# A change to a kernel

A Trainium2 kernel in raw Bass. Each change is traced through the code before it is run; then its result is given, and at the end why.

## The inputs

From the reference program:

~~~python
D_MODEL = 2048
BATCH = 1
SEQ = 512
DEPTH = 1
CHUNK = 64
N_PREV_CHUNKS = 8
BAND = (N_PREV_CHUNKS + 1) * CHUNK
ATTN_HEADS = 8
ATTN_HEAD_DIM = 128
ATTN_WIDTH = ATTN_HEADS * ATTN_HEAD_DIM
REL_CLIP = 128
SSM_WIDTH = D_MODEL // 2
SSM_GROUP = 16
SSM_GROUPS = SSM_WIDTH // SSM_GROUP
SSM_STATE = 64
DT_MIN = 0.001
DT_MAX = 0.1
IN_SPLITS = (ATTN_WIDTH, 2 * ATTN_WIDTH, 3 * ATTN_WIDTH, 3 * ATTN_WIDTH + SSM_WIDTH,
             3 * ATTN_WIDTH + SSM_WIDTH + D_MODEL)
IN_WIDTH = 3 * ATTN_WIDTH + SSM_WIDTH + 2 * D_MODEL
PEER_HEADS = 8
PEER_NKEYS = 128
PEER_EXPERTS = PEER_NKEYS * PEER_NKEYS
PEER_HALF = 128
PEER_QDIM = 2 * PEER_HALF
PEER_TOPK = 16
PEER_BLOCK = 128
PLE_DIM = 256
LN_EPS = 1e-5
kernel_name = "hybrid_chunk_attn_s5_peer_deepnorm"
~~~

The reference program's inputs, by name, type and shape:

~~~text
x: float32 [1, 512, 2048]
p: float32 [1, 1, 512, 256]
ln_in_g: float32 [2048]
ln_in_b: float32 [2048]
w_in: float32 [1, 2048, 8192]
attn_rel_bias: float32 [1, 8, 257]
ssm_lam_re: float32 [1, 64, 64]
ssm_lam_im: float32 [1, 64, 64]
ssm_log_dt: float32 [1, 64]
ssm_b_re: float32 [1, 64, 64, 16]
ssm_b_im: float32 [1, 64, 64, 16]
ssm_c_re: float32 [1, 64, 16, 64]
ssm_c_im: float32 [1, 64, 16, 64]
ssm_d: float32 [1, 64, 16]
w_ssm_glu: float32 [1, 1024, 1024]
w_attn_up: float32 [1, 1024, 2048]
w_ssm_up: float32 [1, 1024, 2048]
w_mix_out: float32 [1, 2048, 2048]
ln1_g: float32 [1, 2048]
ln1_b: float32 [1, 2048]
w_peer_q: float32 [1, 2048, 2048]
peer_sub_keys: float32 [1, 8, 2, 128, 128]
peer_u: float32 [1, 16384, 2048]
peer_v: float32 [1, 16384, 2048]
ple_w_in: float32 [1, 256, 2048]
ple_norm_g: float32 [1, 2048]
ple_w_gate: float32 [1, 2048, 2048]
ln2_g: float32 [1, 2048]
ln2_b: float32 [1, 2048]
~~~

## The kernel

This version passes the check below. Parts that the changes do not touch are left out, as marked.

~~~python
import concourse.bass as bass
import numpy as np
from concourse import mybir
F32 = mybir.dt.float32
F32R = mybir.dt.float32r
U32 = mybir.dt.uint32
ALU = mybir.AluOpType
ACT = mybir.ActivationFunctionType
AX = mybir.AxisListType
P = 128
S = 512
D = 2048
TT = S // P
DC = D // P
# ... lines 15 to 23 left out
RH, NK, TOPK = 8, 128, 16
EB = NK
SB = EB // 4
GATES_AT = 2
U_PLAIN, U_LATE = 16, 12
TD = TT - 1
SD = TD * P
SB_EARLY = HEADS
PAIRS = SB // 2
T_PART, C_PART = TD - 1, 2
# ... lines 34 to 39 left out
          (3, 0): 0, (3, 1): 1, (3, 2): 7}
V_TILES = tuple(T_PART if c == C_PART else TD for c, k in V_SLABS)
V_AT = tuple(sum(V_TILES[:m]) for m in range(9))
# ... lines 43 to 49 stand in the diff
ROWS = 4
PLE = 256
LN2_ORDER = (TD,) + tuple(range(TD))
# ... lines 53 to 56 left out
SL = 2048
HALF = SL // 2
N_IN = 64
# ... lines 60 to 62 left out
N_U, N_V = 128, 128
# ... lines 64 to 68 left out
AT_U = AT_GATE + N_GATE
AT_V = AT_U + N_U
N_SLABS = AT_V + N_V
# ... lines 72 to 77 left out
BLK_V = BLK_U + U_PLAIN + U_LATE
FAST = (N_U - U_PLAIN - U_LATE) // 2
# ... lines 80 to 82 left out
RAW_FAST = AT_U // 2 + U_PLAIN // 2
RAW_LATE = RAW_FAST + FAST_G
RAW_V = RAW_LATE + U_LATE // 2
HI_LATE = 2 * (AT_U + U_PLAIN)
# ... lines 87 to 89 left out
TWO_PI_2 = float(np.round((2 * np.pi - TWO_PI_1) * 2.0**19) / 2.0**19)
TWO_PI_3 = float(2 * np.pi - TWO_PI_1 - TWO_PI_2)
ROUND = 1.5 * 2.0**23
PI_F32 = 3.1415925
def pair_of(q):
    return slice(2 * (q % 2), 2 * (q % 2) + 2)
# ... lines 96 to 112 left out
def build_trunk(nc, x, p_t, vecs, weights, band_ext, lam_re, lam_im, log_dt, b_in, c_in, d_skip,
                keys_t, ple_w, out):
    kb = 1024
    base = 1152
    ring_at, a_at = base, base + 48 * kb
    c_at = a_at + 64 * kb
    k_at = c_at + 32 * kb
    w_at = k_at + 2 * kb
    def sb(name, shape, at, dt=F32):
        return nc.alloc_sbuf_tensor_at(name, shape, dt, offset=int(at))
    def w(name, shape, at_kb, dt=F32):
        return sb(name, shape, w_at + at_kb * kb, dt)
# ... lines 125 to 132 left out
    ident = sb("ident", [P, P], k_at)
# ... lines 134 to 139 left out
    lane = sb("lane", [P, TT], k_at + 1664)
# ... lines 141 to 186 left out
    y2_lo = sb("y2_lo", [P, WC, S], a_at + 48 * kb, F32R)
    res = sb("res", [P, TT, D], a_at)
    emb = sb("emb", [P, TT, D], a_at + 32 * kb)
# ... lines 190 to 203 left out
    mt = [w(f"mt{i}", [P, S], 70 + 2 * i) for i in range(2)]
    top_v = w("top_v", [P, TT, TOPK], 74)
    top_i = w("top_i", [P, TT, TOPK], 74.25, U32)
# ... lines 207 to 212 left out
    b_ln_in = sb("b_ln_in", [P, D], c_at)
    ln_g = sb("ln_g", [P, D], c_at)
    ln_b = sb("ln_b", [P, D], c_at + 8 * kb)
    pw_sb = sb("pw_sb", [P, 2, D], c_at + 16 * kb)
    emb_g = sb("emb_g", [P, D], c_at)
# ... lines 218 to 221 left out
    sel_i = sb("sel_i", [P, TT, P], c_at + 26 * kb)
    sel_j = sb("sel_j", [P, TT, P], c_at + 28 * kb)
# ... lines 224 to 226 left out
    pos = sb("pos", [P, TT, PICKS], c_at + 24 * kb, U32)
    pos_a = sb("pos_a", [P, TT, PICKS], c_at, U32)
    pos_b = sb("pos_b", [P, TT, PICKS], c_at + 2 * kb, U32)
    pos_af = sb("pos_af", [P, TT, PICKS], c_at + 4 * kb)
    pos_bf = sb("pos_bf", [P, TT, PICKS], c_at + 6 * kb)
    eq_a = sb("eq_a", [P, TT, TOPK, TOPK], c_at + 8 * kb)
# ... lines 233 to 242 stand in the diff
             [w("ew_hi10", [P, 4, SD], 24, F32R), w("ew_hi11", [P, 4, SD], 54, F32R)]]
    ew_lo = [[sb(f"ew_lo0{k}", [P, 4, SD], c_at + (6 + 12 * k) * kb, F32R) for k in range(2)],
             [w("ew_lo10", [P, 4, SD], 48, F32R), w("ew_lo11", [P, 4, SD], 60, F32R)]]
    ew = sb("ew", [P, 4, SD], c_at + 24 * kb)
    row = [sb("row0", [P, D], a_at + 56 * kb)] + [w(f"row{i}", [P, D], 8 * (i - 1)) for i in range(1, ROWS)]
    def block_sb(name, at, dt=F32):
        return sb(name, [P, HALF], at, dt)
    x_raw = [sb(f"x_raw{i}", [P, SL], a_at + (48 + 8 * i) * kb) for i in range(2)]
# ... lines 251 to 256 left out
    t_at = [a_at + 48 * kb, a_at, a_at + 16 * kb, a_at + 32 * kb]
# ... lines 258 to 267 left out
    zeros = w("zeros", [P, SD], 66)
    expert_f = w("expert_f", [P, PICKS], 66)
    expert_u = w("expert_u", [P, PICKS], 66.5, U32)
    cell_f = w("cell_f", [P, PICKS], 67)
    cell_u = w("cell_u", [P, PICKS], 67.5, U32)
# ... lines 273 to 285 stand in the diff
    out_banks = [ps[4:8], ps[0:4]]
    gate_banks = [[ps[b] for b in (2, 3, 6, 7)], [ps[b] for b in (0, 1, 4, 5)]]
# ... lines 288 to 290 left out
    def dram(name, shape):
        return nc.dram_tensor(name, shape, F32, kind="Internal").ap()
    h0_d = dram("h0_d", [TT, P, D])
    res_d = dram("res_d", [TT, P, D])
    h12_d = dram("h12_d", [2, P, WC, HN])
    gate_d = dram("gate_d", [2 * DC, P, S])
    u_d = dram("u_d", [P, LC, NC])
    k_d = dram("k_d", [GCH, CB_G, (2 * LC - 1) * GCH])
    act_d = dram("act_d", [SB, P, 4, SD])
# ... lines 300 to 305 stand in the diff
    def sm(name):
        sem[name] = nc.alloc_semaphore(name)
# ... lines 308 to 342 left out
    gate_placed = [sm(f"gate_placed{t}") for t in range(TD)]
    act_stored = [sm("act_stored0"), sm("act_stored1")]
    aux_landed = [sm("aux_landed0"), sm("aux_landed1")]
    ew_made, v_done, v_added = sm("ew_made"), sm("v_done"), sm("v_added")
    ln2_landed, out_stored = sm("ln2_landed"), sm("out_stored")
    branch_made = sm("branch_made")
    rows_laid, tables_made = sm("rows_laid"), sm("tables_made")
    act_landed, row_used = sm("act_landed"), sm("row_used")
    row_landed = [sm(f"row_landed{i}") for i in range(ROWS)]
    part_used = sm("part_used")
    part_landed = [sm(f"part_landed{i}") for i in range(ROWS)]
# ... lines 354 to 379 left out
    with block:
        def lay_rows(queue, sbn, c):
# ... lines 382 to 387 stand in the diff
                sp.wait_ge(lo_made, 2 * n + 1)
                sp.dma_start(raw[slot][:, :], weights[bass.ds(n, 1), :, :].rearrange("a p n -> (a p) n")
# ... lines 390 to 406 left out
            sp.dma_start(band_d, bass.AP(band_ext.tensor, 127, [[384, HEADS], [-1, P], [1, 2 * P]])
                         ).then_inc(band_laid, 16)
            sp.wait_ge(band_laid, 16)
            with sp.Fori(0, HEADS) as i:
                sp.wait_ge(ef_made, i + 1)
                sp.dma_start(c_s[:, :, :, :], c_in[bass.ds(i, 1)].rearrange("a p r q c -> (a p) r q c")
                             ).then_inc(c_landed, 16)
                for b in range(8):
# ... lines 415 to 420 stand in the diff
                        sp.dma_start(band[:, 0:192], bias[:, 0:192]).then_inc(band_landed, 16)
                        sp.dma_start(band[64:P, 192:256], bias[64:P, 192:256]).then_inc(band_landed, 16)
# ... lines 423 to 439 left out
            def row(j):
                return vecs[j:j + 1, :].rearrange("a d -> (a d)").partition_broadcast(P)
# ... lines 442 to 447 left out
            def load_wide(at, i):
                sp.wait_ge(lo_made, 2 * (at + i) + 1)
                sp.dma_start(raw[i % 2][:, :].rearrange("p (s n) -> p s n", s=4),
                             weights[at + i // 4 * 4:at + i // 4 * 4 + 4, :, i % 4 * 512:(i % 4 + 1) * 512
# ... lines 452 to 455 left out
            sp.dma_start(b_ln_in[:, :], row(1)).then_inc(ln_in_landed, 16)
# ... lines 457 to 459 left out
            sp.dma_start(ln_g[:, :], row(2)).then_inc(ln1_landed, 16)
            sp.dma_start(ln_b[:, :], row(3)).then_inc(ln1_landed, 16)
# ... lines 462 to 470 left out
            sp.dma_start(emb_g[:, :], row(4)).then_inc(emb_g_landed, 16)
# ... lines 472 to 478 left out
            for j in range(N_GATE // 2):
# ... lines 480 to 484 left out
                for z in range(4):
                    sp.dma_start(gates_d[bass.ds(4 * j + z, 1)].rearrange("a b p t -> p (a b) t"),
                                 zeros[:, :].unsqueeze(1).to_broadcast([P, 4, SD])).then_inc(zeros_laid, 16)
# ... lines 488 to 490 left out
            for n in range(2, U_PLAIN + 2):
                load_slab(AT_U + n, n % 2)
                if 4 <= n < 10:
                    to, of, stored = saves[n - 4]
                    if n == 4:
                        sp.wait_ge(picks_made, 1)
                    sp.dma_start(to, of).then_inc(stored, 16)
            def load_fast(n, h, i):
                sp.dma_start(fast_raw(h, i)[:, :], weights[bass.ds(n, 1), :, :].rearrange("a p n -> (a p) n")
                             ).then_inc(raw_landed[i] if h == 0 else x_raw_landed[i], 16)
            def load_pair(g, h):
                for i in range(2):
                    sp.wait_ge(prod_lo, 14 * g + 7 * h + 5 + 2 * i)
                    load_fast(AT_U + U_PLAIN + 4 + 4 * g + 2 * h + i, h, i)
            sp.wait_ge(t1_moved, 1)
            for i in range(2):
                load_fast(AT_U + U_PLAIN + 2 + i, 1, i)
# ... lines 508 to 515 left out
            def load_late(n):
                sp.wait_ge(dve_lo_made, n - 2 + 1)
                sp.dma_start(raw[n % 2][:, :],
                             weights[bass.ds(AT_V - U_LATE + n, 1), :, :].rearrange("a p n -> (a p) n")
                             ).then_inc(raw_landed[n % 2], 16)
            def load_aux(sbn, k):
                sp.dma_start(act_in[k][:, :, :], act_d[bass.ds(sbn, 1)].rearrange("a p b t -> (a p) b t")
                             ).then_inc(aux_landed[k], 16)
                sp.dma_start(gate_in[k][:, :, :], gates_d[bass.ds(sbn, 1)].rearrange("a b p t -> p (a b) t")
                             ).then_inc(aux_landed[k], 16)
            load_late(2)
# ... lines 527 to 533 stand in the diff
            load_aux(1, 1)
            sp.wait_ge(res_stored, 16 * TT)
            for t in range(TT):
# ... lines 537 to 547 left out
            def expert_slab(J, m):
                c, k = V_SLABS[m]
                sp.dma_start(raw[m % 2][:, :],
                             weights[bass.ds(AT_V + 8 * J + 4 * k + c, 1), :, :].rearrange("a p n -> (a p) n")
# ... lines 552 to 557 left out
            def expert_pair(J, second, first, follows):
                load_expert_slab(J, 2)
                if second:
                    sp.wait_ge(ew_made, 4 * (J + 1) + 1)
# ... lines 562 to 567 stand in the diff
                if follows:
# ... lines 569 to 580 stand in the diff
                sp.wait_ge(h_ready, 2 * TT - pool_count(2) + nth + 1)
                sp.dma_start(out[t * P:(t + 1) * P, :], res[:, t, :]).then_inc(out_stored, 16)
            sp.wait_ge(out_stored, 16 * TT)
            sp.wait_ge(h0_stored, 16 * TT)
        @block.gpsimd
        def _(pool):
            pool.memset(ident[:, :], 0.0)
            pool.iota(iota[:, :], [[1, P]], base=0, channel_multiplier=0,
                      allow_small_or_imprecise_dtypes=True)
            pool.iota(lane[:, :], [[P, TT]], base=0, channel_multiplier=1,
                      allow_small_or_imprecise_dtypes=True)
            pool.drain()
            pool.affine_select(out=ident[:, :], in_=ident[:, :], compare_op=ALU.not_equal, fill=1.0, base=0,
                               pattern=[[-1, P]], channel_multiplier=1).then_inc(ident_made, 1)
            pool.sem_inc(lo_made, 3)
            for counter, credits in ((evac, 2), (mt_turned, 2), (mt_used, 2), (v_added, V_EACH), (blk_done, 1),
                                     (ef_made, 1), (max_made, 1), (pv_done, 1),
                                     (glu_made, 1), (merged, 1), (ew_made, 1), (v_done, 1), (g_stored[0], 16),
                                     (g_stored[1], 16), (k_stored, 16), (act_stored[0], 16), (act_stored[1], 16),
# ... lines 600 to 629 left out
            def low_part(j, slot):
                for half in range(2):
                    part = slice(half * HALF, (half + 1) * HALF)
                    pool.wait_ge(hi_made, 4 * j + 2 * slot + half + 1)
                    pool.tensor_tensor(wlo[slot][:, part], raw[slot][:, part],
                                       whi[slot][:, part].bitcast(F32), ALU.subtract).then_inc(lo_made, 1)
# ... lines 636 to 660 left out
            f_wide = [R(n).unsqueeze(2).to_broadcast([P, QN, GCH]) for n in ("fr", "fi")]
            half_t1 = t1[:, 0:QN * GCH].rearrange("p (q c) -> p q c", c=GCH)
            half_t2 = t2[:, 0:QN * GCH].rearrange("p (q c) -> p q c", c=GCH)
            low_part(0, 1)
# ... lines 665 to 667 left out
            low_part(1, 0)
# ... lines 669 to 675 left out
            low_part(1, 1)
            def low_parts(first, end):
                with pool.Fori(first, end) as j:
                    for slot in range(2):
                        low_part(j, slot)
            low_parts(2, (AT_U + U_PLAIN) // 2)
            places_d = gates_d.rearrange("a b p t -> (a b p t)").unsqueeze(1)
            pool.wait_ge(places_made, 1)
            pool.wait_ge(zeros_laid, 16 * SB)
            for k in range(PICKS):
                for t in range(TD):
                    if k > 0:
                        pool.wait_ge(gate_placed[t], 16 * k)
                    pool.indirect_dma_start(out=places_d,
                                            out_offset=bass.IndirectOffsetOnAxis(ap=place_u[:, t, k:k + 1], axis=0),
# ... lines 691 to 718 stand in the diff
                if k >= ROWS:
                    pool.wait_ge(row_used, k - ROWS + 1)
                if k > 0:
                    gather_row(k)
                if k >= ROWS:
                    pool.wait_ge(part_used, k - ROWS + 1)
# ... lines 725 to 731 stand in the diff
            copy = ACT.Copy
            def normalise(tiles, first, t, nth=None):
# ... lines 734 to 753 left out
            def first_hi(slot, half):
                act.wait_ge(raw_landed[slot], 16)
                part = slice(half * HALF, (half + 1) * HALF)
                act.activation(whi[slot][:, part], raw[slot][:, part], copy).then_inc(hi_made, 1)
            for t in range(TT):
                std_of(0, t)
                act.wait_ge(rstd_ready, t + 1)
                for part in (slice(0, D),) if t < TD else (slice(512 * n, 512 * (n + 1)) for n in range(4)):
                    act.activation(xt[:, t, part], xt[:, t, part], copy, scale=rstd[:, t:t + 1]).then_inc(x_normed, 1)
# ... lines 763 to 775 left out
            act.wait_ge(x_normed, TD + 4)
            for t in range(TT):
                act.dma_start(h0_d[t], xt[:, t, :]).then_inc(h0_stored, 16)
            def head(i, begins):
# ... lines 780 to 798 left out
                def exps(t):
                    n = (t + 1) * P
                    act.wait_ge(max_made, TT * i + t + 2)
                    act.activation(prob[:, t, 0:n], prob[:, t, 0:n], ACT.Exp, bias=neg_max[:, t:t + 1],
                                   accum_out=row_sum[:, t:t + 1]).then_inc(exp_made, 1)
# ... lines 804 to 866 left out
                act.activation(y_attn[:, bass.ds(i, 1), :], ps_y[:, :].unsqueeze(1), copy).then_inc(branch_made, 1)
# ... lines 868 to 876 left out
            def next_hi(at, j, s, used_sem, used):
# ... lines 878 to 880 left out
                for half in range(2):
                    part = slice(half * HALF, (half + 1) * HALF)
                    act.activation(whi[slot][:, part], raw[slot][:, part], copy).then_inc(hi_made, 1)
# ... lines 884 to 913 left out
            def queries(start, end, more=None):
                with act.Fori(start, end) as j:
                    for s in range(2):
# ... lines 917 to 920 left out
                        act.activation(mt[s][:, :], ps_p[s][:, :], copy).then_inc(evac, 1)
# ... lines 922 to 933 left out
            for t in range(TD):
# ... lines 935 to 937 left out
            normalise_1(TD)
# ... lines 939 to 942 left out
            def squares(o):
                act.drain()
                act.activation(junk[:, :], emb[:, :, :].rearrange("p t d -> p (t d)")[:, bass.ds(o * 1024, 1024)],
                               ACT.Square, accum_out=sq_sum[:, bass.ds(o, 1)]).then_inc(sq_made, 1)
# ... lines 947 to 960 left out
            def expert_hi(slot, landed):
                act.wait_ge(raw_landed[slot], 16 * landed)
                for half in range(2):
                    part = slice(half * HALF, (half + 1) * HALF)
                    act.activation(whi[slot][:, part], raw[slot][:, part], copy).then_inc(hi_made, 1)
            def store_acts(j, s):
                e = 4 * j + s
                act.drain()
                act.dma_start(act_d[bass.ds(j, 1), :, s, :].rearrange("a p t -> (a p) t"),
# ... lines 970 to 979 stand in the diff
                for s in range(4):
                    e = 4 * j + s
# ... lines 982 to 992 left out
            def round_product(k, of):
                act.activation(p_hi[k][:, :], of, copy).then_inc(prod_hi, 1)
# ... lines 995 to 998 left out
            def round_quarter(k, g, h):
                of, i = {0: (0, 0), 4: (1, 0), 5: (3, 1)}[k]
                wait_fast_raw(act, g, h, i)
                act.wait_ge(prod_done, 14 * g + 7 * h + k + 1)
                round_product(k, fast_quarters(h)[of])
            def first_products():
                act.wait_ge(blk_done, BLK_U + U_PLAIN - 1)
                round_quarter(0, 0, 0)
                for k in (2, 1, 3):
                    round_sum(k, 0, 0)
# ... lines 1009 to 1015 stand in the diff
                bank = ps[4:8] if h == 0 else ps[0:4]
                done = 14 * g + 7 * h + 7
# ... lines 1018 to 1038 left out
            def last_out(g, h, lays):
                block_out(1, g, h)
                block_out(0, g, h)
                if lays:
                    for i in range(2):
                        lay_rows(act, U_PLAIN // 4 + g + SB_EARLY, 2 * h + i)
# ... lines 1045 to 1048 left out
            with act.Fori(GATES_AT - 1, U_PLAIN // 4 - 1) as j:
                experts(j)
            experts(U_PLAIN // 4 - 1, True)
            act.wait_ge(blk_done, BLK_U + U_PLAIN)
# ... lines 1053 to 1055 left out
            with act.Fori(1, SB - SB_EARLY - U_PLAIN // 4) as g:
                for h in range(2):
                    fast_pair(g, h)
            fast_pair(SB - SB_EARLY - U_PLAIN // 4, 0)
            fast_pair(SB - SB_EARLY - U_PLAIN // 4, 1, lays=False)
            with act.Fori(SB - SB_EARLY - U_PLAIN // 4 + 1, FAST_G - 1) as g:
# ... lines 1062 to 1066 left out
            with act.Fori(0, U_LATE // 4) as j:
                for s in range(4):
                    n = 4 * j + s
                    act.wait_ge(blk_done, BLK_U + U_PLAIN + n)
                    expert_hi((s + 1) % 2, RAW_LATE + 2 * j + (s + 1) // 2 + 1)
                    expert_out(j + SB - U_LATE // 4, s, BLK_U + U_PLAIN + n, ps_p)
            def expert_pair(J, nxt, last):
                for m in range(7 if last else 8):
# ... lines 1075 to 1077 left out
                    for half in range(2):
                        part = slice(half * HALF, (half + 1) * HALF)
                        act.activation(whi[slot][:, part], raw[slot][:, part], copy).then_inc(hi_made, 1)
# ... lines 1081 to 1094 left out
        def _(pe):
# ... lines 1096 to 1127 left out
            def wide_group(at, g, banks, left_hi, left_lo, ready=None, by_tile=False):
                for i in range(4):
# ... lines 1130 to 1137 left out
                    if by_tile and i == 3:
                        for t in range(TT):
                            for c in range(4):
                                last = chunk(t, c)
                            last.then_inc(tile_done if t < TD else blk_done, 1)
# ... lines 1143 to 1149 left out
            def turn_x(t, c):
                pe.wait_ge(x_normed, t + 1 if t < TD else TD + 1 + c // 4)
# ... lines 1152 to 1168 left out
            for t in range(TT):
                if t == 1:
                    pe.wait_ge(b_rows_landed, 16)
                    pe.transpose(ps[0][:, 0:DC], b_rows[:, :], ident[0:DC, 0:DC]).then_inc(b_turned, 1)
# ... lines 1173 to 1261 left out
            def two_blocks(n, slot, blk, rhs, pieces=False):
                for half in range(2):
# ... lines 1264 to 1268 left out
                    for c in range(WC):
                        if pieces and c % 2 == 0:
                            pe.wait_ge(split_lo_made, c // 2 + 1)
                        part = slice(half * HALF + c * P, half * HALF + (c + 1) * P)
# ... lines 1273 to 1330 left out
            def experts(j, late):
                for s in range(4):
                    e = 4 * j + s
                    pe.wait_ge(evac, EV_U + (U_PLAIN if late else 0) + e + 1)
# ... lines 1335 to 1366 left out
            pe.wait_ge(evac, EV_U + U_PLAIN + 2)
# ... lines 1368 to 1376 left out
            def expert_pair(J, now, first=False, last=False):
# ... lines 1378 to 1397 left out
                for m in range(LAST_SLABS if last else 8):
                    if m == 1:
                        pe.wait_ge(ew_made, 4 * J + 5)
                    if first and m == 2:
                        pe.wait_ge(evac, EV_U + U_PLAIN + U_LATE + 2)
# ... lines 1403 to 1414 left out
        def _(dve):
            def tt(o, a, b, op):
                return dve.tensor_tensor(o, a, b, op)
# ... lines 1418 to 1437 left out
            def turned_lo():
                for t in range(TT):
                    for g in range(4):
                        dve.wait_ge(turn_hi, 4 * t + g + 1)
                        part = slice(4 * g, 4 * g + 4), slice(t * P, (t + 1) * P)
                        tt(h1_lo[:, part[0], part[1]], turn_bank(t, g)[:, :].rearrange("p (c t) -> p c t", c=4),
                           h1_hi[:, part[0], part[1]].bitcast(F32), ALU.subtract).then_inc(turn_lo, 1)
# ... lines 1445 to 1632 left out
            with dve.Fori(0, DC // 2) as j:
                for s in range(2):
# ... lines 1635 to 1644 left out
                    split(up_m[:, :].unsqueeze(1), m_hi[:, at, :], m_lo[:, at, :]).then_inc(merged, 1)
# ... lines 1646 to 1651 left out
            def out_tile(g, t):
                part = res[:, t, 512 * g:512 * (g + 1)]
# ... lines 1654 to 1716 left out
            dve.tensor_scalar(sq_tot[:, :], sq_tot[:, :], 1.0 / D, EPS, ALU.mult, ALU.add).then_inc(ms_ready, 1)
# ... lines 1718 to 1727 left out
            def embed(g, t):
                dve.wait_ge(gate_read, 8 + 4 * g + t + 1)
                at, add = bass.ds(g * 512, 512), emb_add[:, :, :].rearrange("p t n -> p (t n)").unsqueeze(1)
                tt(add, gate_s[t][:, :].unsqueeze(1), emb[:, t:t + 1, at], ALU.mult).then_inc(gate_used, 1)
# ... lines 1732 to 1760 left out
            dve.tensor_scalar(pos_a[:, :, :], pos[:, :, :], 4, None, ALU.logical_shift_right)
            dve.tensor_scalar(pos_b[:, :, :], pos[:, :, :], 15, None, ALU.bitwise_and)
# ... lines 1763 to 1766 left out
            with dve.Fori(0, RH) as j:
                at, one, two = bass.ds(j * TOPK, TOPK), bass.ds(2 * j, 1), bass.ds(2 * j + 1, 1)
                wide = [P, TT, TOPK, TOPK]
                for t in range(TT):
                    for eq, of in ((eq_a, pos_af), (eq_b, pos_bf)):
                        tt(eq[:, t, :, :], iota[:, 0:TOPK].unsqueeze(1).to_broadcast([P, TOPK, TOPK]),
                           of[:, t, at].unsqueeze(2).to_broadcast([P, TOPK, TOPK]), ALU.is_equal)
# ... lines 1774 to 1777 left out
                for eq, sel in ((eq_a, sel_i), (eq_b, sel_j)):
# ... lines 1779 to 1786 left out
            tt(g4, g4, gate_rec[:, :].unsqueeze(2).to_broadcast([P, TT * RH, TOPK]), ALU.mult)
            dve.scalar_tensor_tensor(place_f[:, :, :], sel_i[:, 0:TD, :], float(NK), sel_j[:, 0:TD, :], ALU.mult, ALU.add)
            dve.drain()
            for t in range(TD):
                dve.tensor_scalar(place_f[:, t, :], place_f[:, t, :], float(SD), lane[:, t:t + 1], ALU.mult, ALU.add)
            dve.drain()
            dve.tensor_copy(place_u[:, :, :], place_f[:, :, :]).then_inc(places_made, 1)
            dve.wait_ge(zeros_laid, 16 * SB)
            dve.tensor_copy(gate_p[:, :], sel_g[:, TD, :])
            dve.scalar_tensor_tensor(expert_f[:, :], sel_i[:, TD, :], float(NK), sel_j[:, TD, :], ALU.mult, ALU.add)
            dve.drain()
            dve.tensor_copy(expert_u[:, :], expert_f[:, :])
            dve.tensor_scalar(cell_f[:, :], expert_f[:, :], float(P), lane[:, 0:1], ALU.mult, ALU.add)
# ... lines 1800 to 1823 stand in the diff
            def weighted_lo(nxt, q):
                hi, lo, at = ew_hi[nxt][q // 2], ew_lo[nxt][q // 2], pair_of(q)
# ... lines 1826 to 1829 left out
            def low_part(J, m):
                low_part_of(U_LATE + 8 * J + m, m % 2)
# ... lines 1832 to 1839 left out
            b_11, b_12, b_21, b_22 = ([tile[:, cs, ts].bitcast(F32) for tile in (h1_hi, h1_lo)] for cs, ts in (
                (slice(0, WC), slice(0, HN)), (slice(0, WC), slice(HN, S)), (slice(WC, DC), slice(0, HN)),
                (slice(WC, DC), slice(HN, S))))
# ... lines 1843 to 1864 left out
            def product_lo(k, g, h):
# ... lines 1866 to 1868 left out
                of = {0: a11, 4: a12, 5: a22, 6: a21}[k] if k in (0, 4, 5, 6) else p_sum[k][:, :]
                tt(p_lo[k][:, :], of, p_hi[k][:, :].bitcast(F32), ALU.subtract).then_inc(prod_lo, 1)
# ... lines 1871 to 1927 left out
            dve.wait_ge(blk_done, BLK_U + U_PLAIN - 1)
# ... lines 1929 to 1933 left out
            dve.wait_ge(blk_done, BLK_U + U_PLAIN)
# ... lines 1935 to 1951 left out
            low_part(0, 0)
            dve.wait_ge(res_back, 16 * TT)
            def evacuate(J, c, t, m, done):
                dve.wait_ge(v_done, V_AT[8] * J + V_AT[m] + done + 1)
# ... lines 1956 to 1986 stand in the diff
                if q % 2 == 0:
                    dve.wait_ge(aux_landed[q // 2], 32 * (J + 2))
                weighted(q).then_inc(ew_mul, 1)
            def split_weights(J, nxt, q):
                dve.wait_ge(ew_hi_made, 4 * J + q + 1)
# ... lines 1992 to 2019 stand in the diff
                add_part()
# ... lines 2021 to 2040 stand in the diff
            def stats(c, tiles=range(TD)):
                dve.drain()
                for t in tiles:
                    quarter(res, t, c)
            def centre(t):
                dve.scalar_tensor_tensor(res[:, t, :], res[:, t, :], mv[:, t, 0:1], ln2_g[:, :], ALU.subtract, ALU.mult)
            def finish(t, nth):
                dve.wait_ge(std_ready, 2 * TT + nth + 1)
                dve.reciprocal(rstd[:, t:t + 1], std[:, t:t + 1])
                dve.drain()
# ... lines 2051 to 2064 stand in the diff
            dve.drain()
            for c in range(4):
                quarter(res, TD, c)
            dve.drain()
# ... lines 2069 to 2083 stand in the diff
            evacuate(J, 2, 1, 5, 2)
            low_part(J, 7)
            stats(2, range(T_PART))
# ... lines 2087 to 2091 left out
                variance(t)
            last_quarter(0, 3)
            centre(0)
# ... lines 2095 to 2102 stand in the diff
    return a.reshape(chunks, P, a.shape[1] // P, P).transpose(2, 1, 0, 3)
def _slabs(i):
    order = [b for h in range(HEADS)
             for b in (24 + h, h, 8 + h, 16 + h, 32 + 4 * h, 33 + 4 * h, 34 + 4 * h, 35 + 4 * h)]
    parts = [_blocks(i["w_in"][0], DC)[order].reshape(N_IN, P, SL)]
    glu = _blocks(i["w_ssm_glu"][0], WC).reshape(N_GLU, 2, P, HALF).transpose(0, 2, 1, 3)
    parts.append(glu.reshape(N_GLU, P, SL))
    up = np.stack([_blocks(i["w_attn_up"][0], WC), _blocks(i["w_ssm_up"][0], WC)], 1)
    parts.append(up.transpose(0, 2, 1, 3, 4).reshape(N_UP, P, SL))
    for name in ("w_mix_out", "w_peer_q", "ple_w_gate"):
        parts.append(_blocks(i[name][0], DC).reshape(DC, P, SL))
    parts.append(i["peer_u"][0].reshape(EB, P, DC, P).transpose(0, 3, 2, 1).reshape(N_U, P, SL))
    parts.append(i["peer_v"][0].reshape(SB, 4, P, 4, 512).transpose(0, 3, 2, 1, 4).reshape(N_V, P, SL))
    return np.concatenate(parts, 0)
def _states(a):
    return a.reshape(QN, 2, ST).transpose(1, 2, 0).reshape(P, QN)
def kernel(**inputs):
# ... lines 2120 to 2125 left out
    names = ("ln_in_g", "ln_in_b", "ln1_g", "ln1_b", "ple_norm_g", "ln2_g", "ln2_b")
    arrays = {
        "x": i["x"][0],
        "p_t": i["p"][0, 0].T.reshape(2, P, S).transpose(1, 0, 2),
        "vecs": np.stack([i[n].reshape(D) for n in names]),
        "weights": _slabs(i),
# ... lines 2132 to 2139 left out
        "ple_w": i["ple_w_in"][0].reshape(2, P, D).transpose(1, 0, 2),
# ... lines 2141 to 2144 left out
    out = nc.dram_tensor("out_dram", (S, D), F32, kind="ExternalOutput").ap()
# ... lines 2146 to 2148 left out
~~~

## The check

Each version is built for the chip and then run in the instruction-level simulator with its race detector on. The run must end, and the outputs must be finite and agree with the reference within bounds. A version can fail by a data race, a semaphore race, a deadlock, NaN or inf, wrong values, a read of memory that it has not written, or a refusal by the build. The simulator fills memory that was never written with NaN and refuses most reads of bytes that still belong to an earlier tile.

## Change 1, to the kernel above

~~~diff
--- before.py
+++ after.py
@@ -43,7 +43,8 @@
 V_EVACS = ((0, 0), (0, 1), (0, 2), (1, 0), (1, 1), (1, 2), (3, 2))
 V_EACH = len(V_EVACS)
 EVAC_WAITS = {(0, 0): 5, (0, 1): 6, (1, 0): 7, (1, 1): 8, (1, 2): 9, (3, 2): 11}
-ROW_EXTRA, PART_EXTRA = (1, 3, 5, 7, 9, 11), (2, 4, 6, 8, 10, 12, 13, 14)
+ROW_EXTRA, PART_EXTRA = tuple(range(2, 12)), (1, 3, 5, 7, 9, 11, 13)
+PART_W = 512 + P
 PICKS = RH * TOPK
 TURN_BANKS = 7
 PLE_TURNS = (7, 11, 13, 14)
@@ -233,10 +234,7 @@
     eq_b = sb("eq_b", [P, TT, TOPK, TOPK], c_at + 12 * kb)
     place_f = sb("place_f", [P, TD, PICKS], c_at + 16 * kb)
     place_u = sb("place_u", [P, TD, PICKS], c_at + 18 * kb, U32)
-    row_i, row_a = (sb(f"row_{n}", [P, PICKS], c_at + kb * at, U32) for n, at in (("i", 0), ("a", 0.5)))
-    row_if, row_af = (sb(f"row_{n}", [P, PICKS], c_at + kb * at) for n, at in (("if", 1), ("af", 1.5)))
-    part_f = sb("part_f", [P, PICKS], c_at + 2 * kb)
-    cell_cf = sb("cell_cf", [P, PICKS], c_at + 2.5 * kb)
+    part_f = sb("part_f", [P, PICKS], c_at)
     act_in = [sb(f"act_in{k}", [P, 4, SD], a_at + (32 + 12 * k) * kb) for k in range(2)]
     gate_in = [sb(f"gate_in{k}", [P, 4, SD], a_at + (38 + 12 * k) * kb) for k in range(2)]
     ew_hi = [[sb(f"ew_hi0{k}", [P, 4, SD], c_at + 12 * k * kb, F32R) for k in range(2)],
@@ -273,13 +271,12 @@
     gate_p = w("gate_p", [P, PICKS], 68)
     act_p = w("act_p", [P, PICKS], 68.5)
     gate_c = sb("gate_c", [P, PICKS], k_at + 512)
-    act_c = w("act_c", [P, PICKS], 69.25)
+    w_c = w("w_c", [P, PICKS], 69.25)
     part_u = w("part_u", [P, PICKS], 76.25, U32)
-    cell_cu = sb("cell_cu", [P, PICKS], k_at, U32)
-    part_row = [w("part0", [P, 512], 30), sb("part1", [P, 512], c_at + 30 * kb), w("part2", [P, 512], 74),
-            w("part3", [P, 512], 70)]
-    ln2_g = w("ln2_g", [P, D], 32)
-    ln2_b = w("ln2_b", [P, D], 40)
+    part_row = [w(f"part{i}", [P, PART_W], 32 + 2.5 * i) for i in range(ROWS)]
+    picked = sb("picked", [P, P], c_at + 30 * kb)
+    ln2_g = sb("ln2_g", [P, D], a_at + 56 * kb)
+    ln2_b = w("ln2_b", [P, D], 0)
     ps = [nc.alloc_psum_tensor(f"bank{i}", [P, S], F32) for i in range(8)]
     ps_p, ps_s, ps_t, ps_x, ps_y = ps[0:2], ps[2:4], ps[4:6], ps[6], ps[7]
     ps_u = ps[2:4]
@@ -300,6 +297,7 @@
     gates_d = dram("gates_d", [SB, 4, P, SD])
     act_last_d = dram("act_last_d", [EB, P, P])
     v_rows_d = dram("v_rows_d", [SB, 4, P, 4, 512])
+    parts_d = dram("parts_d", [SB, 4, P, PART_W])
     band_d = dram("band_d", [HEADS, P, 2 * P])
     y_d = dram("y_d", [P, CB_G, NC])
     sem = {}
@@ -382,6 +380,10 @@
             queue.dma_start(v_rows_d[bass.ds(sbn, 1), :, :, c, :].rearrange("a i p n -> p (a i) n"),
                             weights[bass.ds(AT_V + 4 * sbn + c, 1), :, :].rearrange("a p (i n) -> (a p) i n", i=4)
                             ).then_inc(rows_laid, 16)
+        def lay_parts(queue, sbn):
+            queue.dma_start(parts_d[bass.ds(sbn, 1), :, :, 0:512].rearrange("a i p n -> p (a i) n"),
+                            weights[bass.ds(AT_V + 4 * sbn + C_PART, 1), :, :].rearrange("a p (i n) -> (a p) i n", i=4)
+                            ).then_inc(rows_laid, 16)
         @block.sync
         def _(sp):
             def load_slab(n, slot):
@@ -415,6 +417,8 @@
                     load_slab(8 * i + b + 2, b % 2)
                     if b % 2 == 1:
                         lay_rows(sp, i, b // 2)
+                    else:
+                        lay_parts(sp, 4 * i + b // 2)
                     if b == 1:
                         sp.wait_ge(max_made, TT * i + 1)
                         bias = band_d[bass.ds(i, 1)].rearrange("a p n -> (a p) n")
@@ -527,7 +531,7 @@
             for t in range(TD):
                 sp.wait_ge(gate_placed[t], 16 * PICKS)
             for h in range(2):
-                sp.wait_ge(act_stored[h], 32 * 8 + 16)
+                sp.wait_ge(act_stored[h], 48 * 8 + 16)
             sp.wait_ge(prod_done, ALL_PRODUCTS)
             load_aux(0, 0)
             load_late(3)
@@ -562,6 +566,10 @@
                     load_aux(2 * J + 3, 1)
                 for m in range(3, 8):
                     load_expert_slab(J, m)
+                    if m == 4 and not follows:
+                        sp.wait_ge(row_used, PICKS - ROWS + 2)
+                        sp.dma_start(ln2_g[:, :], row(5)).then_inc(ln2_landed, 16)
+                        sp.dma_start(ln2_b[:, :], row(6)).then_inc(ln2_landed, 16)
                 if first:
                     sp.wait_ge(ew_made, 4 * (J + 1) + 3)
                     load_aux(2 * J + 4, 0)
@@ -569,12 +577,10 @@
                     load_expert_slab(J + 1, 0)
                     load_expert_slab(J + 1, 1)
             for h in range(2):
-                sp.wait_ge(act_stored[h], 32 * (EB // 2) + 16)
+                sp.wait_ge(act_stored[h], 48 * (EB // 2) + 16)
             expert_pair(0, False, True, True)
             with sp.Fori(1, PAIRS - 2) as J:
                 expert_pair(J, True, True, True)
-            sp.dma_start(ln2_g[:, :], row(5)).then_inc(ln2_landed, 16)
-            sp.dma_start(ln2_b[:, :], row(6)).then_inc(ln2_landed, 16)
             expert_pair(PAIRS - 2, True, False, True)
             expert_pair(PAIRS - 1, False, False, False)
             for nth, t in enumerate(LN2_ORDER):
@@ -691,28 +697,26 @@
                                             in_=sel_g[:, t, k:k + 1], in_offset=None, compute_op=ALU.add
                                             ).then_inc(gate_placed[t], 16)
             experts_d = v_rows_d.rearrange("a i p c n -> (a i p) (c n)")
-            parts_d = v_rows_d.rearrange("a i p c n -> (a i p c) n")
+            parts = parts_d.rearrange("a i p n -> (a i p) n")
             cells_d = act_last_d.rearrange("a p t -> (a p t)").unsqueeze(1)
-            cells_cd = act_d.rearrange("a p b t -> (a p b t)").unsqueeze(1)
             def gather_act(k):
-                for to, of, cell in ((act_p, cells_d, cell_u), (act_c, cells_cd, cell_cu)):
-                    pool.indirect_dma_start(out=to[:, k:k + 1], out_offset=None, in_=of,
-                                            in_offset=bass.IndirectOffsetOnAxis(ap=cell[:, k:k + 1], axis=0)
-                                            ).then_inc(act_landed, 16)
+                pool.indirect_dma_start(out=act_p[:, k:k + 1], out_offset=None, in_=cells_d,
+                                        in_offset=bass.IndirectOffsetOnAxis(ap=cell_u[:, k:k + 1], axis=0)
+                                        ).then_inc(act_landed, 16)
             def gather_row(k):
                 pool.indirect_dma_start(out=row[k % ROWS][:, :], out_offset=None, in_=experts_d,
                                         in_offset=bass.IndirectOffsetOnAxis(ap=expert_u[:, k:k + 1], axis=0)
                                         ).then_inc(row_landed[k % ROWS], 16)
             def gather_part(k):
-                pool.indirect_dma_start(out=part_row[k % ROWS][:, :], out_offset=None, in_=parts_d,
+                pool.indirect_dma_start(out=part_row[k % ROWS][:, :], out_offset=None, in_=parts,
                                         in_offset=bass.IndirectOffsetOnAxis(ap=part_u[:, k:k + 1], axis=0)
                                         ).then_inc(part_landed[k % ROWS], 16)
             pool.wait_ge(tables_made, 1)
-            pool.wait_ge(rows_laid, 16 * N_V)
+            pool.wait_ge(rows_laid, 16 * (N_V + SB))
             pool.wait_ge(prod_done, ALL_PRODUCTS)
             gather_row(0)
             for h in range(2):
-                pool.wait_ge(act_stored[h], 32 * (EB // 2) + 16)
+                pool.wait_ge(act_stored[h], 48 * (EB // 2) + 16)
             for k in range(8):
                 gather_act(k)
             for k in range(PICKS):
@@ -725,7 +729,7 @@
                 gather_part(k)
                 if k + 8 < PICKS:
                     if k % 8 == 0:
-                        pool.wait_ge(act_landed, 32 * (k + 8))
+                        pool.wait_ge(act_landed, 16 * (k + 8))
                     gather_act(k + 8)
         @block.scalar
         def _(act):
@@ -970,10 +974,12 @@
                               mt[s % 2][:, 0:SD]).then_inc(act_stored[s % 2], 16)
                 act.dma_start(act_last_d[bass.ds(e, 1), :, :].rearrange("a p t -> (a p) t"),
                               mt[s % 2][:, SD:S]).then_inc(act_stored[s % 2], 16)
+                act.dma_start(parts_d[bass.ds(j, 1), s, :, 512:].rearrange("a p t -> (a p) t"),
+                              mt[s % 2][:, T_PART * P:SD]).then_inc(act_stored[s % 2], 16)
             def expert_out(j, s, blk, banks):
                 act.wait_ge(blk_done, blk + 1)
                 act.wait_ge(mt_turned, N_Q + 2)
-                act.wait_ge(act_stored[s % 2], 32 * (2 * j + s // 2) + 16)
+                act.wait_ge(act_stored[s % 2], 48 * (2 * j + s // 2) + 16)
                 act.activation(mt[s % 2][:, :], banks[s % 2][:, :], ACT.Gelu_apprx_tanh).then_inc(evac, 1)
                 store_acts(j, s)
             def experts(j, lasts=False):
@@ -1009,7 +1015,7 @@
                 round_quarter(4, 0, 0)
             def block_out(i, g, h):
                 act.wait_ge(outs_added, 14 * g + 7 * h + (21, 20)[i])
-                act.wait_ge(act_stored[i], 32 * (U_PLAIN // 2 + 2 * g + h) + 16)
+                act.wait_ge(act_stored[i], 48 * (U_PLAIN // 2 + 2 * g + h) + 16)
                 act.activation(mt[i][:, :], (c_1, c_2)[i][:, :], ACT.Gelu_apprx_tanh).then_inc(e_made, 1)
                 store_acts(U_PLAIN // 4 + g, 2 * h + i)
             def fast_pair(g, h, begins=False, ends=False, lays=True):
@@ -1800,24 +1806,9 @@
             dve.drain()
             dve.tensor_copy(cell_u[:, :], cell_f[:, :])
             dve.tensor_copy(gate_c[:, :], sel_g[:, T_PART, :])
-            dve.tensor_copy(row_i[:, :], sel_i[:, T_PART, :])
             dve.scalar_tensor_tensor(part_f[:, :], sel_i[:, T_PART, :], float(NK), sel_j[:, T_PART, :], ALU.mult, ALU.add)
             dve.drain()
-            dve.tensor_scalar(part_f[:, :], part_f[:, :], 4.0, float(C_PART), ALU.mult, ALU.add)
-            dve.tensor_scalar(row_a[:, :], row_i[:, :], 3, None, ALU.bitwise_and)
-            dve.tensor_scalar(row_i[:, :], row_i[:, :], 2, None, ALU.logical_shift_right)
-            dve.drain()
-            dve.tensor_copy(part_u[:, :], part_f[:, :])
-            dve.tensor_copy(row_af[:, :], row_a[:, :])
-            dve.tensor_copy(row_if[:, :], row_i[:, :])
-            dve.drain()
-            dve.scalar_tensor_tensor(cell_cf[:, :], sel_j[:, T_PART, :], 4.0, row_af[:, :], ALU.mult, ALU.add)
-            dve.drain()
-            dve.scalar_tensor_tensor(cell_cf[:, :], row_if[:, :], float(4 * P), cell_cf[:, :], ALU.mult, ALU.add)
-            dve.drain()
-            dve.tensor_scalar(cell_cf[:, :], cell_cf[:, :], float(SD), lane[:, T_PART:T_PART + 1], ALU.mult, ALU.add)
-            dve.drain()
-            dve.tensor_copy(cell_cu[:, :], cell_cf[:, :]).then_inc(tables_made, 1)
+            dve.tensor_copy(part_u[:, :], part_f[:, :]).then_inc(tables_made, 1)
             def weighted(q):
                 at = pair_of(q)
                 return tt(ew[:, at, :], act_in[q // 2][:, at, :], gate_in[q // 2][:, at, :], ALU.mult)
@@ -1956,31 +1947,33 @@
                 at = res[:, t, c * 512:(c + 1) * 512]
                 tt(at, at, ps[V_BANK[c, t]][:, :], ALU.add).then_inc(v_added, 1)
             rows_added, parts_added = [], []
-            def batch_weights(k):
-                if k % 8 == 0 and k == max(len(rows_added), len(parts_added)):
-                    dve.wait_ge(act_landed, 32 * (k + 8))
-                    at = slice(k, k + 8)
-                    tt(act_p[:, at], act_p[:, at], gate_p[:, at], ALU.mult)
-                    tt(act_c[:, at], act_c[:, at], gate_c[:, at], ALU.mult)
             def add_row():
                 k = len(rows_added)
                 if k == PICKS:
                     return
-                batch_weights(k)
+                if k % 8 == 0:
+                    dve.wait_ge(act_landed, 16 * (k + 8))
+                    at = slice(k, k + 8)
+                    tt(act_p[:, at], act_p[:, at], gate_p[:, at], ALU.mult)
                 dve.drain()
                 dve.wait_ge(row_landed[k % ROWS], 16 * (k // ROWS + 1))
                 dve.scalar_tensor_tensor(res[:, TD, :], row[k % ROWS][:, :], act_p[:, k:k + 1], res[:, TD, :],
                                          ALU.mult, ALU.add).then_inc(row_used, 1)
                 rows_added.append(k)
+            def pick_part():
+                k = len(parts_added)
+                if k == PICKS:
+                    return
+                dve.wait_ge(part_landed[k % ROWS], 16 * (k // ROWS + 1))
+                dve.scalar_tensor_tensor(picked[:, :], part_row[k % ROWS][:, 512:], gate_c[:, k:k + 1], ident[:, :],
+                                         ALU.mult, ALU.mult, accum_out=w_c[:, k:k + 1])
             def add_part():
                 k = len(parts_added)
                 if k == PICKS:
                     return
-                batch_weights(k)
-                dve.drain()
-                dve.wait_ge(part_landed[k % ROWS], 16 * (k // ROWS + 1))
+                dve.drain()
                 at = res[:, T_PART, 512 * C_PART:512 * (C_PART + 1)]
-                dve.scalar_tensor_tensor(at, part_row[k % ROWS][:, :], act_c[:, k:k + 1], at, ALU.mult, ALU.add
+                dve.scalar_tensor_tensor(at, part_row[k % ROWS][:, 0:512], w_c[:, k:k + 1], at, ALU.mult, ALU.add
                                          ).then_inc(part_used, 1)
                 parts_added.append(k)
             def make_weights(J, nxt, q):
@@ -1992,28 +1985,38 @@
                 weighted_lo(nxt, q)
             for J in range(PAIRS - 1):
                 nxt = (J + 1) % 2
-                add_row()
+                if J > 0:
+                    add_row()
+                    pick_part()
+                low_part(J, 1)
                 if J > 0:
                     evacuate(J - 1, 3, 2, 7, 3)
-                low_part(J, 1)
-                add_part()
+                    add_part()
                 make_weights(J, nxt, 0)
-                add_row()
+                if J > 0:
+                    add_row()
+                    pick_part()
                 low_part(J, 2)
                 split_weights(J, nxt, 0)
                 evacuate(J, 0, 0, 1, 1)
-                add_part()
+                if J > 0:
+                    add_part()
                 evacuate(J, 0, 1, 1, 2)
-                add_row()
+                if J > 0:
+                    add_row()
+                    pick_part()
                 low_part(J, 3)
-                add_part()
+                if J > 0:
+                    add_part()
                 make_weights(J, nxt, 1)
                 add_row()
+                pick_part()
                 low_part(J, 4)
                 evacuate(J, 0, 2, 1, 3)
                 add_part()
                 split_weights(J, nxt, 1)
                 add_row()
+                pick_part()
                 low_part(J, 5)
                 evacuate(J, 1, 0, 4, 1)
                 make_weights(J, nxt, 2)
@@ -2021,20 +2024,24 @@
                 evacuate(J, 1, 1, 4, 2)
                 add_row()
                 low_part(J, 6)
-                add_part()
                 add_row()
+                pick_part()
                 low_part(J, 7)
                 evacuate(J, 1, 2, 4, 3)
                 split_weights(J, nxt, 2)
                 make_weights(J, nxt, 3)
                 add_part()
                 add_row()
+                pick_part()
                 low_part(J + 1, 0)
                 split_weights(J, nxt, 3)
                 add_part()
+                pick_part()
                 if J in ROW_EXTRA:
                     add_row()
+                add_part()
                 if J in PART_EXTRA:
+                    pick_part()
                     add_part()
                 dve.drain()
             J = PAIRS - 1
@@ -2051,14 +2058,16 @@
                 dve.scalar_tensor_tensor(res[:, t, :], res[:, t, :], rstd[:, t:t + 1], ln2_b[:, :], ALU.mult, ALU.add
                                          ).then_inc(h_ready, 1)
             add_row()
+            pick_part()
+            low_part(J, 1)
             evacuate(J - 1, 3, 2, 7, 3)
-            low_part(J, 1)
-            add_row()
-            for n in range(PICKS - len(parts_added)):
-                add_part()
-            low_part(J, 2)
+            add_part()
             for n in range(PICKS - len(rows_added)):
                 add_row()
+            low_part(J, 2)
+            for n in range(PICKS - len(parts_added)):
+                pick_part()
+                add_part()
             evacuate(J, 0, 0, 1, 1)
             evacuate(J, 0, 1, 1, 2)
             low_part(J, 3)
@@ -2069,15 +2078,15 @@
             variance(TD)
             low_part(J, 4)
             evacuate(J, 0, 2, 1, 3)
+            stats(0)
             dve.wait_ge(ln2_landed, 32)
             centre(TD)
-            stats(0)
             low_part(J, 5)
-            finish(TD, 0)
             evacuate(J, 1, 0, 4, 1)
             evacuate(J, 1, 1, 4, 2)
+            finish(TD, 0)
+            low_part(J, 6)
             quarter(res, T_PART, C_PART)
-            low_part(J, 6)
             evacuate(J, 1, 2, 4, 3)
             stats(1)
             evacuate(J, 2, 0, 5, 1)
@@ -2095,8 +2104,8 @@
             last_quarter(1, 4)
             finish(0, 1)
             centre(1)
+            finish(1, 2)
             last_quarter(2, 6)
-            finish(1, 2)
             centre(2)
             finish(2, 3)
 def _blocks(a, chunks):
~~~

### Trace

1. Hunks in order.
- Constants: `ROW_EXTRA` becomes 2..11 (ten values), `PART_EXTRA` becomes seven odd values, and `PART_W` = 640.
- Buffers: the `row_*` tables, `cell_cf`, `cell_cu` and `act_c` go; `w_c` and `picked` arrive. `part_row` is four [P, 640] tiles at w 32, 34.5, 37, 39.5. `ln2_g` moves onto `row[0]` and `ln2_b` onto `row[1]`.
- DRAM `parts_d` [32, 4, P, 640] is added, with `lay_parts` on `rows_laid`, once for each even b.
- SP: `act_stored` factor 32 becomes 48; the ln2 loads move into the last pair behind `row_used`.
- Pool: one gather per act, `act_landed` at 16 each, parts gathered from `parts_d`.
- ACT: `store_acts` gains a third DMA, and the waits use 48.
- DVE: index tables are cut, `pick_part` is added, and the row and part schedule and the tail are reordered.

2. Who fills `parts_d`? `lay_parts(sp, 4 * i + b // 2)` runs for b = 0, 2, 4, 6 over eight heads, so sbn is 0..31, each once, columns 0:512. `store_acts` writes `parts_d[j, s, :, 512:]`, disjoint columns. Pool waits for `rows_laid` at `16 * (N_V + SB)`, that is 160 DMAs, which are 128 plus 32. It then waits for `act_stored[h]` at `48 * (EB // 2) + 16`: 64 stores of three DMAs plus one credit of 16. Both are full totals, so all of the data has landed before a part is gathered.

3. Is the index right? The rearrange `(a i p)` gives row (4a+i)*128+p. `part_f` = sel_i*128 + sel_j is that number, exact in fp32. A gathered row holds 512 values plus 128 activations by token. `pick_part` multiplies by `gate_c[:, k:k+1]` and `ident` and accumulates; on partition p only token p survives. `cell_cu`, which lay over `ident` at k_at, is gone, so nothing in the diff spoils `ident`.

4. Is `w_c` read stale? `accum_out=w_c[:, k:k+1]` is later read as the scalar of `add_part`, whose first act is `dve.drain()`. That closes the same-engine hazard. `picked` is never read.

5. Space: the parts fill w 32 to 42 KiB, inside the old ln2 span of 32 to 48. `picked` at c_at+30 KiB lies in the old `part1`, past `ew` (24 to 30). `ln2_g` lies on `row0` (a_at+56 KiB) and `ln2_b` on `row1` (w 0). Last uses: row 124 sits in slot 0 and row 125 in slot 1, needing `row_used` of 126. SP waits for `PICKS - ROWS + 2` = 126. No overwrite is left there. This also matches a `row_used` with no credit.

6. `act_landed`: Pool gathers acts 0..7, then waits for 128 before act 8; at k = 8 it waits for 256. Each DVE wait `16 * (k + 8)` covers exactly acts 0..k+7, and Pool waits for the same count before it issues any later act, so no later gather can fill it early. The product over eight columns is followed by a drain.

7. Totals on DVE. With J = 0 the unguarded `add_row` calls number five; J > 0 adds three. Rows: 5 + 14*8 + 10 = 127, and the tail's `add_row` makes 128. Parts: J = 0 has five, counting the printed unchanged `add_part()` between `make_weights(J, nxt, 2)` and `evacuate(J, 1, 1, 4, 2)`; J > 0 has eight. 5 + 112 + 7 = 124, the tail adds one and its loop three. Each pick has its own add. Totals agree, but order is another question.

8. How far may rows run ahead of parts? Pool iteration k is:
`wait row_used k-3; gather_row(k); wait part_used k-3; gather_part(k)`.
So `gather_row(k)` lies behind iteration k-1's wait, `part_used >= k - 4`. DVE's `add_row` for index k waits on `row_landed[k % ROWS]`, so it needs parts_added >= k - 4. The lead (rows minus parts) just before any `add_row` must be at most 4, since DVE itself supplies `part_used` in order.

9. The lead inside one J > 0 trip, starting at d: five pairs go d+1, d. Then comes
`add_row()` / `low_part(J, 6)` / `add_row()`,
where the removed `add_part()` used to stand. The second `add_row` meets lead d+1. Then `add_part` gives d+1, `add_row` d+2, `add_part` d+1. The optional extra row gives d+2, and `add_part` gives d+1 (d without the extra). A part extra takes one more off. The condition is therefore d <= 3 at every trip start.

10. Lead at each trip's start:
- J=1: 0 (5/5). Part extra only, so J=2 starts at -1 (13/14).
- J=3 starts at 0 (22/22), J=4 at 0 (31/31), J=5 at 1, J=6 at 1, J=7 at 2, J=8 at 2.
- J=9 at 3, J=10 at 3 (85/82). In J=10 the second row meets lead 4, allowed, and so does the extra row.
- J=11 starts at 94 rows and 90 parts: lead 4.

The negative side is harmless: part k needs `row_used >= k - 3`, and the lead never falls below -1.

11. J=11 by hand. Five pairs bring 99 rows and 95 parts. `add_row` after `evacuate(J, 1, 1, 4, 2)` is index 99: it needs 95 parts, has 95, and passes, giving 100/95. After `low_part(J, 6)`, `add_row` is index 100, slot 0, waiting for `row_landed[0] >= 16 * 26 = 416`. Rows 0, 4, ..., 96 have given 25 * 16 = 400. Row 100 comes in Pool iteration 100, but Pool is in iteration 99 at `part_used >= 99 - 4 + 1 = 96`. `part_used` is 95. The 96th increment is the `add_part` that stands behind this `add_row` on DVE.

12. Could something else release it? The only printed increment of `part_used` is in `add_part`. Some entries of Pool's credit tuple are left out; the guard `if k >= ROWS` with `k - ROWS + 1` is the form of a counter that starts at zero. Program order on both queues is fixed, so the cycle DVE on row 100, Pool on part 95 used, stands on every schedule.

13. Remaining places: `finish(TD, 0)` follows `centre(TD)` with evacuations between, and `centre(TD)` waits for `ln2_landed` at 32. These lie after the stall. No race found so far is met earlier.

14. Weighing: the data path, indices and semaphore totals hold. The interleave does not: ten row extras against few part extras, with two adjacent rows, exceed the four-slot lead in trip 11. The forecast is that the kernel builds, runs most of the expert pass and then stops, with DVE and Pool waiting on each other.

Verdict before the run: it deadlocks (chance of passing: 4 in 100).

### Result

The version deadlocked.

~~~text
DeadlockException: Deadlock detected!
simulate(): machine quiescent with 47 timeline(s) still parked — deadlock:
  core 0 I-12676: parked on SemWait { wait: SyncWait { sync_type: semaphore, id: 224, ant_name: Some("dve_lo_made"), wait_mode: sem_ge_reg, wait_value: None, wait_reg: Some("PE_tmp_12673") }, receive_overhead_ns: 29 }
~~~

## Trying a fix

Step 11 found it: DVE waits for row 100 while Pool needs `part_used` 96 and has 95. The printed I-12676, with register `PE_tmp_12673`, likely is PE awaiting the stalled DVE's `dve_lo_made`; the other 46 timelines are not shown. Later `ROW_EXTRA` trips bound the lead.

~~~diff
--- before.py
+++ after.py
@@ -44,5 +44,5 @@
 V_EACH = len(V_EVACS)
 EVAC_WAITS = {(0, 0): 5, (0, 1): 6, (1, 0): 7, (1, 1): 8, (1, 2): 9, (3, 2): 11}
-ROW_EXTRA, PART_EXTRA = tuple(range(2, 12)), (1, 3, 5, 7, 9, 11, 13)
+ROW_EXTRA, PART_EXTRA = tuple(range(5, 15)), (1, 3, 5, 7, 9, 11, 13)
 PART_W = 512 + P
 PICKS = RH * TOPK
~~~

Ten extra rows and seven extra parts remain, so totals before the tail stay 127 and 124. Trip starts now lie between -2 and 2, and the tail starts at 3; no row meets a lead above 4, and no part needs a row not yet released. No buffer moves. The remaining risk is a fault in the reordered tail, which the failed run never reached; its printed waits look satisfiable. Chance of passing: 84 in 100.

The patched version passed the check.

The pass confirms that `part_used` now releases every gathered row in the simulator; the patched version was not run on a chip. The patch cures the fault and gives up only the early start of the extra rows. That PE owns the printed wait was read from the name of its register; the waiting line is left out. The reordered tail was not tested alone.

## Why change 1 failed

The rule comes from Pool's program order: a row's gather stands behind the part wait of the iteration before it, so rows may lead parts by at most four before an `add_row()`. Before the change, an `add_part()` stood between the rows around `low_part(J, 6)`, and the extras mostly alternated. The circular wait is in the program's own semaphores, so a chip would hang too (not run).

The trace in hindsight. The forecast was right, by the real cause. Steps 8 to 11 decided it, and all recount correctly.

Step 12 rested partly on left-out lines: that `part_used` starts without credit was read from the form of the guard, as was the remark on `row_used` in step 5. The stall agrees with the former. The patched version keeps the `parts_d` layout, `w_c`, the 48-unit counts and the LayerNorm tiles over the row buffers, so its pass agrees with steps 2 to 6 and 13, for the simulator only. The trace named no second fault, and the patched run showed none.

To carry over. When two consumers share one in-order gather queue with a fixed number of slots each, and a change alters how often or in what order they are called, compute the running difference of their counts before every blocking call, since equal final totals do not exclude a deadlock midway.
